# A change to a kernel

A Trainium2 kernel in raw Bass. Each change is traced through the code before it is run; then its result is given, and at the end why.

## The inputs

From the reference program:

~~~python
D_MODEL = 1024
BATCH = 1
SEQ = 256
DEPTH = 1
HEAD_DIM = 64
N_MOBA_HEADS = 6
N_DIL_HEADS = 6
N_MEM_HEADS = 4
N_MEM = 256
MOBA_BLOCK = 256
MOBA_TOPK = 3
MOBA_QCHUNK = 128
DIL_PATTERNS = ((128, 1), (512, 4), (2048, 16))
DIL_BLOCK = 128
D_FF = 2816
CONV_WIDTH = 3
ROPE_THETA = 10000.0
EPS = 1e-6
N_BRANCHES = 3
MOBA_W = N_MOBA_HEADS * HEAD_DIM
DIL_W = N_DIL_HEADS * HEAD_DIM
MEM_W = N_MEM_HEADS * HEAD_DIM
IN_COLS = 3 * MOBA_W + 3 * DIL_W + MEM_W + N_BRANCHES * D_MODEL
DEPTH_2 = 2
CHUNK = 64
Q_BLOCK = 128
LN_EPS = 1e-5
DEEPNORM_ALPHA = (2 * DEPTH_2) ** 0.25
DEEPNORM_BETA = (8 * DEPTH_2) ** -0.25
FFN_RES = 0.5
H_A = 8
HD_A = 64
ROT_A = HD_A // 4
ROPE_THETA_2 = 500000.0
A_W = H_A * 2 * HD_A
H_B = 16
P_B = 64
D_INNER = H_B * P_B
G_B = 2
N_B = 128
CONV_B = 4
CONV_DIM = D_INNER + 2 * G_B * N_B
H_C = 16
HD_C = 64
C_W = H_C * HD_C
N_BRANCH = 3
BR_W = 1024
_SEGMENTS = (A_W, A_W, A_W, D_INNER, CONV_DIM, H_B, C_W, C_W, C_W, N_BRANCH * D_MODEL)
def setup_inputs(seed=0):
    out = dict(first_inputs(seed))
    for name, value in second_inputs(seed + 1).items():
        if name != "x":
            out[name + "_2"] = value
    return out
def setup_inputs(seed=0):
    import zlib
    import numpy as np
    out = dict(_drawn_inputs(seed))
    spreads = {}
    factors = {'mix_norm_g': 8.0,
     'mem_norm_g': 8.0,
     'moba_q_norm_g': 8.0,
     'moba_k_norm_g': 8.0,
     'dil_q_norm_g': 8.0,
     'dil_k_norm_g': 8.0,
     'mem_q_norm_g': 8.0,
     'mem_k_norm_g': 8.0,
     'ffn_norm_g': 3.871,
     'ffn_conv_b': 7.688,
     'gate_bias_2': 8.0,
     'diff_lambda_2': 6.242,
     'diff_subln_g_2': 33.284,
     'ssm_conv_b_2': 8.0,
     'ssm_A_log_2': 27.856,
     'ssm_D_2': 29.426,
     'ssm_norm_g_2': 26.473}
    for name, (base, spread) in spreads.items():
        noise = np.random.default_rng([zlib.crc32(name.encode()), seed]).standard_normal(out[name].shape)
        drawn = base * np.exp(spread * noise) if base else spread * noise
        out[name] = jnp.asarray(drawn.astype(out[name].dtype))
    for name, factor in factors.items():
        out[name] = (out[name] * factor).astype(out[name].dtype)
    return out
~~~

## The kernel

This version passes the check below. Parts that the changes do not touch are left out, as marked.

~~~python
from contextlib import ExitStack
import numpy as np
import concourse.bass as bass
from concourse import mybir
ALU = mybir.AluOpType
ACT = mybir.ActivationFunctionType
F32 = mybir.dt.float32
F32R = mybir.dt.float32r
I32 = mybir.dt.int32
AX_X = mybir.AxisListType.X
P = 128
D = 1024
TOK = 256
T = TOK // P
KD = D // P
FF = 2816
KF = FF // P
FFC = KF // 2
HD = 64
# ... lines 20 to 29 left out
RMS_EPS = 1e-6
# ... lines 31 to 46 left out
N_XBC = 12
# ... lines 48 to 105 left out
class Plan:
# ... lines 107 to 129 left out
    def ffn(self, staged):
        f = {"first": int(staged), "stage": self.stage, "slot0": self.slot, "free0": list(self.free),
# ... lines 132 to 160 left out
def split_later(steps):
    order, moved = list(steps), set()
    for i in range(len(order) - 1):
        if order[i][0] == "split" and i not in moved and order[i + 1][0] not in ("half", "drain", "split"):
            order[i], order[i + 1] = order[i + 1], order[i]
            moved.add(i + 1)
# ... lines 167 to 242 left out
def program(nc, ins, out, decay_rows):
# ... lines 244 to 248 left out
    ffn0 = plan.ffn(False)
# ... lines 250 to 257 left out
    with ctx:
# ... lines 259 to 286 left out
        xhat = vc
# ... lines 288 to 299 left out
        ffn_g = kT[:, 0:4, :].rearrange("p a n -> p (a n)")
# ... lines 301 to 320 left out
        small = sb("small", [P, 256])
# ... lines 322 to 333 left out
        ps = ctx.enter_context(nc.psum_tensor("ps", [P, 8, BANK], F32))
        S0, S1, TB, OB = 4, 5, 6, 7
# ... lines 336 to 339 left out
        ident, ones, after, from_on = (cst(n) for n in ("ident", "ones", "after", "from_on"))
# ... lines 341 to 345 left out
        drained = [sem(f"drained{b}") for b in range(4)]
        multiplied, in_loaded, par1_loaded, par_loaded, rows1_loaded = (sem(n) for n in ("multiplied", "in_loaded", "par1_loaded", "par_loaded", "rows1_loaded"))
        rows_loaded, gb_loaded, rows1_turned, rows_turned, cols_ready = (sem(n) for n in ("rows_loaded", "gb_loaded", "rows1_turned", "rows_turned", "cols_ready"))
        sq_ready, out_done, rows_normed, hat_turned, xT_act = (sem(n) for n in ("sq_ready", "out_done", "rows_normed", "hat_turned", "xT_act"))
        xT_dve, g1_loaded, x_added, conv_begun, conv_tap = (sem(n) for n in ("xT_dve", "g1_loaded", "x_added", "conv_begun", "conv_tap"))
# ... lines 351 to 381 left out
        root_asked, root_done = sem("root_asked"), sem("root_done")
# ... lines 383 to 393 left out
            def link(self, ins):
                self.n += 1
                ins.then_inc(self.sem, 1)
                return self.n
            def sync(self, n=None):
                self.eng.wait_ge(self.sem, self.n if n is None else n)
        block = ctx.enter_context(nc.Block())
        @block.sync
        def _(sp):
# ... lines 403 to 494 left out
            sp.dma_start(ffn_g, ins["ffn_norm_g"][0:1, :].to_broadcast([P, D])).then_inc(g1_loaded, 16)
# ... lines 496 to 499 left out
            ffn_loads(None, ffn0, "w_ffn_up", "w_ffn_down", first_stage)
# ... lines 501 to 555 left out
        def branch1_banks(j):
            return ((0, 1, S0), (S1, TB, OB))[j % 2]
        spread_root, root_diag = conv_s[:, 0, 0:TOK], conv_s[:, 1, 0:TOK]
        def row_root(t, event=0):
            return small[:, 64 + 2 * event + t:65 + 2 * event + t]
# ... lines 561 to 577 left out
        ffns = [ffn0] + [f for layer in layers for f in (layer[0], layer[3])]
# ... lines 579 to 600 left out
        def up_places(f, it, j):
            b = 2 * (j % 2)
            return f["slot0"] + 2 * (j - f["first"]), b, [f["free0"][n] + f["first"] + it for n in (b, b + 1)]
        @block.tensor
        def _(pe):
# ... lines 606 to 757 left out
            def first_rows(f, event, turn):
                for t in range(T):
                    for side, b in enumerate(row_banks(f, t)):
                        pe.wait_ge(drained[b], f["free0"][b])
# ... lines 762 to 772 left out
            def turn_first(f):
                for t in range(T):
                    b = row_banks(f, t)[1]
                    pe.wait_ge(drained[b], f["free0"][b] + 1)
                    for k in range(2):
                        tr = pe.transpose(tiles(OB)[:, k, t * P:(t + 1) * P], conv_s[:, t, k * P:(k + 1) * P], ident)
# ... lines 779 to 825 left out
            def warm(b, n):
                for _ in range(n):
                    pe.matmul(bank(b)[:, P:2 * P], ident, ident, start=True, stop=True)
# ... lines 829 to 852 left out
            warm(3, 3)
            pe.wait_ge(x_loaded[1], 16)
            turn_raw(x, 1)
            warm(3, 3)
# ... lines 857 to 898 left out
            def out1_of(u):
# ... lines 900 to 906 left out
                for m in range(2):
                    for k in range(nt):
                        v = V_COL[p] + HD * m
                        mm = pe.matmul(ps[HD * m:HD * (m + 1), OB, (u % 4) * P:(u % 4 + 1) * P], tok1[:, k, v:v + HD],
# ... lines 911 to 918 left out
                elif step[0] == "conv_rows":
                    conv_rows()
                elif step[0] == "memory":
                    pe.wait_ge(cols_ready, 1)
                    pe.wait_ge(mem_loaded, 2 * 16)
                    for t in range(T):
                        turn_raw(gb, t)
                elif step[0] == "spread":
                    spread()
                elif step[0] == "pair1":
                    pair1(step[1])
                elif step[0] == "score1":
                    score1(step[1])
                elif step[0] == "turn1":
                    turn1(step[1])
                elif step[0] == "out1":
                    out1_of(step[1])
            pe.wait_ge(in_loaded, 16)
            pe.wait_ge(o1_split, PAIRS)
            wait_drained(pe, None, head1[-2])
            for j in range(4):
                s = branch1_slot0 + j
                if j >= 2:
                    pe.wait_ge(branch1_free, j - 1)
                w = block(s, TOK)
                for q in range(HALVES):
                    wait_block(None, s, q)
                    k0 = 0
                    for r, n in enumerate(BRANCH_TILES):
                        for k in range(k0, k0 + n):
                            mm = product(tiles(branch1_banks(j)[r])[:, q, :], [v[:, k, q * P:(q + 1) * P] for v in w],
                                         [a[:, k, :] for a in acts["o1T"]], k == k0, k == k0 + n - 1)
                        k0 += n
                    used(mm, q)
            pe.wait_ge(branch1_free, 3)
# ... lines 954 to 959 stand in the diff
            for L in range(LAYERS):
                ffn1, mix, out2, ffn2 = layers[L]
                def turn_rows():
                    pe.wait_ge(rows_loaded, lap(L, 5 * 16, 5 * 16))
                    pe.wait_ge(drained[3], ffn1["free0"][3] + FFC // 2 + 1)
                    pe.transpose(bank(3)[:, 0:N_ROWS2], rows[0:N_ROWS2, 0, :], ident[0:N_ROWS2, 0:N_ROWS2])
                    pe.transpose(bank(3)[:, P:P + N_CONV2], rows[0:N_CONV2, 1, :], ident[0:N_CONV2, 0:N_CONV2])\
                        .then_inc(rows_turned, 1)
                def dt_rows():
                    pe.wait_ge(dtw_low, L + 1)
                    for k in range(KD):
                        mm = product(ps[0:NH, OB, 0:TOK], [dtw_hi[:, k, :], dtw_lo[:, k, :]], [a[:, k, :] for a in acts["xT"]],
                                     k == 0, k == KD - 1)
                    mm.then_inc(dt_product, 1)
                def dt():
                    pe.wait_ge(dt_copied, L + 1)
                    for t in range(T):
                        tr = pe.transpose(ps[:, TB, t * NH:(t + 1) * NH], dt_row[:, t * P:(t + 1) * P], ident[0:NH, 0:NH])
                    tr.then_inc(dt_ready, 1)
                def cum_rows():
                    pe.wait_ge(dt_done, L + 1)
                    pe.wait_ge(d_masked, lap(L, 2 * DH, 2 * DH))
                    for t in range(T):
                        pe.matmul(ps[0:NH, S0, t * P:(t + 1) * P], dts[:, 4, t * NH:(t + 1) * NH], upto[:, 0:P], start=True, stop=True)
                    pe.matmul(ps[:, S1, 0:NH], after, dts[:, 4, 0:NH], start=True, stop=True).then_inc(cum_ready, 1)
                def cum_cols():
                    pe.wait_ge(cum_copied, L + 1)
                    for t in range(T):
                        tr = pe.transpose(ps[:, S1, (2 + t) * NH:(3 + t) * NH], cum_row[:, t * P:(t + 1) * P], ident[0:NH, 0:NH])
                    tr.then_inc(cum_turned, 1)
                def turn_qk(j):
                    which, hp = j % 2, j // 2
                    src = (qa, ka)[which]
                    wait_drained(pe, L, mix[which + 3 * (hp // 2)])
# ... lines 994 to 1024 left out
                def dout(u):
# ... lines 1026 to 1034 left out
                    for k in range(nt):
                        mm = pe.matmul(ps[:, OB, (u % 4) * P:(u % 4 + 1) * P], wt[:, u % 2, k * P:(k + 1) * P],
# ... lines 1037 to 1121 left out
                def kout(p):
# ... lines 1123 to 1131 left out
                    causal_values(OB, p, vc, [ex[:, m, 0:CAUS] for m in range(2)]).then_inc(s_out, 1)
# ... lines 1133 to 1161 left out
        def _(act):
            chain = Chain(act, act_chain)
# ... lines 1164 to 1197 left out
            def sigmoid(places, done):
                for e in places:
                    chain.link(act.activation(e, e, ACT.Ln, bias=1.0))
                chain.sync()
                for e in places:
                    act.activation(e, e, ACT.Exp, scale=-1.0).then_inc(done, 1)
            def drain_gate1(c, part):
                k = 4 * c.index
                places = [wide[:, k + 2 * j:k + 2 * j + 2, :] for j in range(2)]
                if part in (1, 2):
                    j = part - 1
                    act.wait_ge(drained[2 * c.pair + j], c.need[2 * c.pair + j] + 1)
                    chain.link(act.activation(places[j], places[j], ACT.Exp, scale=-1.0))
                if part == 2:
                    chain.sync()
                    for e in places:
                        ins_ = act.activation(e, e, ACT.Ln, bias=1.0)
                    chain.link(ins_)
                if part == 3:
                    chain.sync()
                    for e in places:
                        act.activation(e, e, ACT.Exp, scale=-1.0).then_inc(gate_ready, 1)
            def drain_gate(L, c, part, bias):
                if part == 0:
                    wait_products(act, L, c)
                if part < 2:
                    for f in range(2):
                        k = 4 * c.index + 2 * part + f
                        ins_ = act.activation(wide[:, k, :], tiles(2 * c.pair + part)[:, f, :], ACT.Exp, scale=-1.0, **bias(k))
                    ins_.then_inc(drained[2 * c.pair + part], 1)
                    return
                places = [wide[:, 4 * c.index + 2 * j:4 * c.index + 2 * j + 2, :] for j in range(2)]
                if part == 2:
                    wait_drained(act, L, c)
                    for e in places:
                        ins_ = act.activation(e, e, ACT.Ln, bias=1.0)
                    chain.link(ins_)
                else:
                    chain.sync()
                    for e in places:
                        act.activation(e, e, ACT.Exp, scale=-1.0).then_inc(gate_ready, 1)
            def square(src, event, t):
                if 2 * event + t:
                    act.wait_ge(sq_ready, 2 * event + t)
# ... lines 1242 to 1248 stand in the diff
                               accum_out=small[:, 70 - n:71 - n]).then_inc(sq_ready, 1)
            def ffn_silu(f, event, base, z):
                norm_highs(event, xT_hi, base, range(1))
                split(None, f["slot0"])
                norm_highs(event, xT_hi, base, range(1, T))
                for b in (1, 3):
                    act.wait_ge(drained[b], f["free0"][b])
                for t in range(T):
                    b = row_banks(f, t)[0]
                    if t < T - 1:
                        act.wait_ge(rows_up, 2 * f["stage_nth"] + 1)
                    else:
                        act.wait_ge(stage_used, 2 * f["stage"] + 1)
                    act.activation(act_s[:, t, 0:TOK], bank(b)[:, 0:TOK], ACT.Silu).then_inc(drained[b], 1)
                    split_half(None, f["slot0"] + 1, t)
                act.wait_ge(first_turned, f["stage_nth"] + 1)
                act.activation(h2_hi[:, 0:2, :], tiles(OB), ACT.Copy).then_inc(h_hi, 1)
                with act.Fori(0, FFC // 2) as it:
                    for j in (1, 2):
                        s, b, free = up_places(f, it, j)
                        split(None, s + HIGHS, it)
                        act.wait_ge(multiplied, s + 1 + it * 4)
                        act.wait_ge(drained[b + 1], free[1])
                        act.activation(act_s[:, j % 2, :], bank(b), ACT.Silu).then_inc(drained[b], 1)
                        split(None, s + 1 + HIGHS, it)
                down_splits(f, z)
            def ffn_conv(f):
                def up(it, js):
                    for j in js:
                        for side in range(2):
                            split(None, f["slot0"] + 2 * j + side + HIGHS, it)
                        act.wait_ge(multiplied, f["slot0"] + 2 * j + 2 + it * 4)
                        if j == 0:
                            act.wait_ge(h_ready, it * 2 + 2)
                        for side, dst in enumerate((act_s, conv_s)):
                            for ft in range(2):
                                tile = it * 4 + (2 * j + ft + side * KF)
                                ins_ = act.activation(
                                    dst[:, j, ft * TOK:(ft + 1) * TOK], tiles(2 * j + side)[:, ft, :], ACT.Identity,
                                    scale=conv1[:, bass.ds(tile + 2 * 2 * KF, 1)],
                                    bias=conv1[:, bass.ds(tile + N_CONV1, 1)])
                        ins_.then_inc(conv_begun, 1)
                        act.wait_ge(drained[2 * j], f["free0"][2 * j] + it + 1)
# ... lines 1292 to 1296 left out
            def raw_highs(event, t, hi):
                act.wait_ge(gain_ready, 1)
                for g in range(2):
                    act.wait_ge(hat_turned, parts_of(event, t, g))
                    for k in range(4):
                        ins_ = act.activation(hi[:, 4 * g + k, t * P:(t + 1) * P], bank(4 + 2 * t + g)[:, k * P:(k + 1) * P], ACT.Copy,
                                              scale=raw_gain(event, 4 * g + k))
# ... lines 1304 to 1325 left out
            def drain_tok(c, part):
# ... lines 1327 to 1330 left out
                for t in range(T):
                    if c.act == "xT":
                        act.wait_ge(root_done, T)
                    else:
                        act.wait_ge(mem_root, 1)
                    act.activation(tok1[:, t, col:col + BANK], bank(2 * c.pair + t), ACT.Copy, scale=row_root(t, int(c.act == "memT")))\
# ... lines 1337 to 1349 left out
            def score1(u):
# ... lines 1351 to 1354 left out
                for m in range(2):
                    ins_ = act.activation(ex[:, u % 2, m * nk:(m + 1) * nk], sm[:, u % 2, m * nk:(m + 1) * nk], ACT.Exp,
                                          scale=-1.0, bias=small[:, at + m:at + m + 1], accum_out=small[:, at + 2 + m:at + 3 + m])
# ... lines 1358 to 1363 left out
            def out1_of(u):
                act.wait_ge(out1_ready, u + 1)
                for place in (o1T, acts["o1T"][0]):
                    ins_ = act.activation(place[:, u // 2, (u % 2) * P:(u % 2 + 1) * P], ps[:, OB, (u % 4) * P:(u % 4 + 1) * P], ACT.Copy)
                ins_.then_inc(out1_copied, 1)
            for step in steps1:
                if step[0] == "memory":
                    memory()
                elif step[0] == "memory_rows":
                    memory_rows()
                elif step[0] == "sines":
                    sines()
                elif step[0] == "drain":
                    if step[1].name == "tok":
                        drain_tok(*step[1:])
                    else:
                        drain_gate1(*step[1:])
                elif step[0] == "split":
                    split_half(None, *step[1:])
                elif step[0] == "pair1":
                    pair1(step[1])
                elif step[0] == "score1":
                    score1(step[1])
                elif step[0] == "turn1":
                    turn1(step[1])
                elif step[0] == "out1":
                    out1_of(step[1])
            for j in range(4):
                split(None, branch1_slot0 + j + HIGHS)
                if j == 3:
                    split(None, out1[0].slot0 + HIGHS)
                act.wait_ge(mixed1, j + 1)
                act.activation(xT_hi[:, 2 * j:2 * j + 2, :], mT[:, 2 * j:2 * j + 2, :], ACT.Copy).then_inc(m_hi, 1)
            for slot in range(out1[0].slot0 + HIGHS + 1, ffn0["slot0"]):
                split(None, slot)
            act.wait_ge(x_added, 1)
            square(x, 2, 0)
            split_half(None, ffn0["slot0"], 0)
            norm_highs(2, xT_hi, 4, range(1))
# ... lines 1403 to 1408 stand in the diff
            act.activation(ones_r, ones, ACT.Copy)
            act.activation(from_on_r, from_on, ACT.Copy).then_inc(sums_ready, 1)
            ffn_conv(ffn0)
            for L in range(LAYERS):
                ffn1, mix, out2, ffn2 = layers[L]
                def drain(c, part):
                    p = c.pair
                    if part and c.name in ("qa", "ka", "va", "zb", "qc", "kc", "vc"):
                        return
                    if c.name in ("qa", "ka"):
                        dst = qa if c.name == "qa" else ka
                        wait_products(act, L, c)
                        for t in range(T):
                            o = dst[:, t, c.index * BANK:(c.index + 1) * BANK].rearrange("p (m d) -> p m d", d=HD)
                            i = bank(2 * p + t).rearrange("p (m d) -> p m d", d=HD)
                            act.activation(o[:, :, 16:HD], i[:, :, 16:HD], ACT.Copy).then_inc(drained[2 * p + t], 1)
                    elif c.name == "va":
                        wait_products(act, L, c)
                        for t in range(T):
                            act.activation(va[:, t, c.index * BANK:(c.index + 1) * BANK], bank(2 * p + t), ACT.Copy)\
                                .then_inc(drained[2 * p + t], 1)
                    elif c.name == "zb":
                        wait_products(act, L, c)
                        if c.index == 0:
                            act.wait_ge(xbc_done, lap(L, 6, 6))
                        else:
                            act.wait_ge(drained[2 * p + 1], c.need[2 * p + 1])
                            wait_drained(act, L, [d for d in mix if d.name == "zb"][0])
                        places = [conv_s[:, j, :] for j in range(2)]
                        for j in range(2):
                            chain.link(act.activation(places[j], bank(2 * p + j), ACT.Exp, scale=-1.0))
                        chain.sync()
                        sigmoid(places, z_exp)
                    elif c.name == "xbc" and part == 0:
# ... lines 1443 to 1445 left out
                        for j in range(2):
                            for f in range(2):
                                k = 4 * c.index + 2 * j + f
                                ins_ = act.activation(conv_s[:, j, f * TOK:(f + 1) * TOK], tiles(2 * p + j)[:, f, :], ACT.Identity,
                                                      scale=cols[:, P + 3 * N_XBC + k:P + 3 * N_XBC + k + 1],
                                                      bias=cols[:, P + 4 * N_XBC + k:P + 4 * N_XBC + k + 1])
                            ins_.then_inc(xbc_begun, 1)
                    elif c.name == "xbc" and part < 3:
                        j = part - 1
                        act.wait_ge(drained[2 * p + j], c.need[2 * p + j] + 1)
                        chain.link(act.activation(act_s[:, j, :], conv_s[:, j, :], ACT.Exp, scale=-1.0))
                        chain.sync()
# ... lines 1458 to 1465 left out
                    elif c.name == "gate":
                        drain_gate(L, c, part, lambda k: {"bias": small[:, 128 + k:129 + k]})
# ... lines 1468 to 1477 left out
                def dt_rows():
                    act.wait_ge(dt_product, L + 1)
                    act.activation(dt_row[:, :], ps[0:NH, OB, 0:TOK], ACT.Copy).then_inc(dt_copied, 1)
                def dt():
                    chain.link(act.activation(dts[:, 5, 0:NH], bcast[:, 272:288], ACT.Exp))
                    act.wait_ge(lam_arg, lap(L, 1, 1))
                    act.activation(small[:, 162:164], small[:, 160:162], ACT.Exp).then_inc(lam_exp, 1)
                    act.wait_ge(dt_arg, lap(L, 1, 1))
                    chain.link(act.activation(dts[:, 2, :], dts[:, 1, :], ACT.Exp, scale=-1.0))
                    chain.sync()
                    act.activation(dts[:, 3, :], dts[:, 2, :], ACT.Ln, bias=1.0).then_inc(dt_log, 1)
# ... lines 1489 to 1495 left out
                def dscore(u):
# ... lines 1497 to 1500 left out
                    for m in range(2):
                        ins_ = act.activation(ex[:, u % 2, m * nk:(m + 1) * nk], sm[:, u % 2, m * nk:(m + 1) * nk], ACT.Exp,
                                              scale=-1.0, bias=small[:, at + m:at + m + 1], accum_out=small[:, at + 2 + m:at + 3 + m])
# ... lines 1504 to 1510 left out
                def dout(u):
# ... lines 1512 to 1514 left out
                    o = ps[:, OB, (u % 4) * P:(u % 4 + 1) * P]
                    act.activation(oA[:, u % 2, (u // 2) * P:(u // 2 + 1) * P], o, ACT.Copy)
                    n = 184 + (u % 2) * DH + u // 2
                    act.activation(act_j[:, :], o, ACT.Square, accum_out=small[:, n:n + 1]).then_inc(d_sq, 1)
                def turn_oa(j):
# ... lines 1520 to 1522 left out
                    for place in (qT, kT_r):
                        ins_ = act.activation(place[:, 2 * j:2 * j + 2, :], tiles(TB + j % 2), ACT.Copy, scale=small[:, 166:167])
                    ins_.then_inc(oa_copied, 1)
                def sdecay(p):
                    for u in (2 * p, 2 * p + 1):
                        act.wait_ge(seg_built, lap(L, u + 1, NH))
                        act.activation(decay_of(u), decay_of(u), ACT.Exp).then_inc(seg_exp, 1)
# ... lines 1530 to 1532 left out
                def snorm(g):
# ... lines 1534 to 1536 left out
                    chain.link(act.activation(r, ps[:, TB + g, 0:TOK], ACT.Ln, scale=1.0 / (4 * P), bias=cst("ln_eps")))
                    chain.sync()
                    act.activation(r, r, ACT.Exp, scale=-0.5).then_inc(y_root, 1)
# ... lines 1540 to 1542 left out
                def kscore(p):
                    for u in (2 * p, 2 * p + 1):
                        b = soft4[:, u % 4, :]
                        act.wait_ge(s_abs, lap(L, u + 1, NH))
                        chain.link(act.activation(b, b, ACT.Exp, scale=-1.0))
                    chain.sync()
                    for u in (2 * p, 2 * p + 1):
                        b = soft4[:, u % 4, :]
                        act.activation(b, b, ACT.Ln, bias=1.0).then_inc(s_log, 1)
# ... lines 1552 to 1557 left out
                def ksum(p):
                    act.wait_ge(s_arg, lap(L, 2 * p + 2, NH))
                    for u in (2 * p, 2 * p + 1):
# ... lines 1561 to 1565 left out
                        act.activation(ex[:, u % 2, 0:CAUS], stick_of(u), ACT.Exp).then_inc(s_exp, 1)
                def kout(p):
                    act.wait_ge(s_out, lap(L, p + 1, NH // 2))
                    for place in (qcT, kcT_r):
                        ins_ = act.activation(place[:, p, :], ps[:, OB, 0:TOK], ACT.Copy)
# ... lines 1571 to 1600 left out
        def _(dve):
            chain = Chain(dve, dve_chain)
            link, sync = chain.link, chain.sync
            roots = [0]
            def ask(ins_):
                ins_.then_inc(root_asked, 1)
                roots[0] += 1
                return roots[0]
            def ask_root(ins_):
                dve.wait_ge(root_done, ask(ins_))
# ... lines 1611 to 1642 left out
            def rms_tile(src, dst, gain, event, t):
                r = small[:, 64 + 2 * event + t:65 + 2 * event + t]
                dve.wait_ge(sq_ready, 2 * event + t + 1)
                ask_root(dve.tensor_scalar(r, r, 1.0 / D, RMS_EPS, ALU.mult, ALU.add))
                rms_scale(src, dst, gain, t, r)
            def rms_scale(src, dst, gain, t, r):
                for g in range(2):
                    n = slice(g * BANK, (g + 1) * BANK)
                    dve.scalar_tensor_tensor(dst[:, t, n], src[:, t, n], r, gain[:, n], ALU.mult, ALU.mult).then_inc(rows_normed, 1)
            def ffn_mul(f, z):
                for t in range(T):
                    a, b = row_banks(f, t)
                    dve.wait_ge(drained[a], f["free0"][a] + 1)
# ... lines 1656 to 1662 left out
                low(h2_lo[:, 0:2, :], tiles(OB), h2_hi[:, 0:2, :]).then_inc(h_lo, 1)
# ... lines 1664 to 1676 left out
            def ffn_conv(f):
                def up(it, js):
                    for j in js:
# ... lines 1680 to 1682 left out
                        for tap in (1, 0):
# ... lines 1684 to 1686 left out
                            for side, dst in enumerate((act_s, conv_s)):
                                for ft in range(2):
                                    tile = it * 4 + (2 * j + ft + side * KF)
                                    o = dst[:, j, ft * TOK + s:(ft + 1) * TOK]
                                    ins_ = dve.scalar_tensor_tensor(
                                        o, tiles(2 * j + side)[:, ft, 0:TOK - s],
                                        conv1[:, bass.ds(tile + tap * 2 * KF, 1)], o, ALU.mult, ALU.add)
# ... lines 1694 to 1698 left out
                        dve.wait_ge(drained[2 * j + 1], f["free0"][2 * j + 1] + it + 1)
# ... lines 1700 to 1708 left out
            def first_roots():
                for t in range(T):
                    r = row_root(t)
                    dve.wait_ge(sq_ready, t + 1)
                    ask_root(dve.tensor_scalar(r, r, 1.0 / D, RMS_EPS, ALU.mult, ALU.add))
# ... lines 1714 to 1720 left out
            def raw_lows(event, t, hi, lo):
                for g in range(2):
                    dve.wait_ge(xT_act, parts_of(event, t, g))
                    for k in range(4):
                        h = hi[:, 4 * g + k, t * P:(t + 1) * P]
                        ins_ = dve.scalar_tensor_tensor(lo[:, 4 * g + k, t * P:(t + 1) * P], bank(4 + 2 * t + g)[:, k * P:(k + 1) * P],
# ... lines 1727 to 1741 left out
            def angles():
                dve.wait_ge(pos_loaded, 2 * 16)
                posf, ang, turns, red = small[:, 80:82], kcT[:, 6, 0:64], kcT[:, 6, 64:128], kcT[:, 7, 0:128]
# ... lines 1745 to 1749 left out
                link(dve.tensor_scalar(turns, ang, float(1 / (2 * np.pi)), 12582912.0, ALU.mult, ALU.add))
# ... lines 1751 to 1756 left out
                for c in (c1, c2, c3):
                    link(dve.scalar_tensor_tensor(ang, turns, -c, ang, ALU.mult, ALU.add))
# ... lines 1759 to 1762 left out
                link(dve.tensor_scalar(red[:, 64:128], ang, halfpi, None, ALU.add))
# ... lines 1764 to 1766 left out
                link(dve.tensor_tensor(red[:, 64:128], red[:, 64:128], turns, ALU.add))
# ... lines 1768 to 1770 left out
            def memory_rows():
                dve.wait_ge(mem_loaded, 2 * 16)
                for t in range(T):
                    r = row_root(t, 1)
                    dve.wait_ge(sq_ready, 2 + t + 1)
                    mem_asked[0] = ask(dve.tensor_scalar(r, r, 1.0 / D, RMS_EPS, ALU.mult, ALU.add))
            def memory():
                dve.wait_ge(root_done, mem_asked[0])
# ... lines 1779 to 1799 left out
            def norm1(n, t):
# ... lines 1801 to 1804 left out
                r = small[:, 84:84 + heads]
# ... lines 1806 to 1808 left out
                link(dve.tensor_reduce(r, squares1(n, t).rearrange("p (h d) -> p h d", d=HD), AX_X, ALU.add))
                sync()
                root_at = ask(dve.tensor_scalar(r, r, HD * RMS_EPS, None, ALU.add))
                if turned:
# ... lines 1813 to 1817 left out
                    link(dve.tensor_tensor(turn, turn, rx, ALU.add))
# ... lines 1819 to 1821 left out
                dve.wait_ge(root_done, root_at)
# ... lines 1823 to 1837 left out
            def peak(L, u, nk, per, masked, peak_):
                at = (u % 4) * 16
                dve.wait_ge(masked, lap(L, u + 1, per))
                dve.tensor_reduce(small[:, at:at + 2], sm[:, u % 2, 0:2 * nk].rearrange("p (m k) -> p m k", k=nk), AX_X, ALU.min).then_inc(peak_, 1)
            def score1(u):
# ... lines 1843 to 1848 left out
                if p < 6:
                    m = cst("moba_far" if p < 3 else "dil_far")[:, P * qt:P * qt + nk]
                    dve.scalar_tensor_tensor(o, i, -SCALE, m.unsqueeze(1).to_broadcast([P, 2, nk]), ALU.mult, ALU.add).then_inc(masked1, 1)
# ... lines 1852 to 1854 left out
            def weigh1(u):
                nk, at = keys1(u), (u % 4) * 16
                dve.wait_ge(exp1, u + 1)
                link(dve.reciprocal(small[:, at + 4:at + 6], small[:, at + 2:at + 4]))
                sync()
                for m in range(2):
                    e = ex[:, u % 2, m * nk:(m + 1) * nk]
                    ins_ = dve.tensor_scalar(e, e, small[:, at + 4 + m:at + 5 + m], None, ALU.mult)
# ... lines 1863 to 1883 left out
            for j in range(4):
# ... lines 1885 to 1891 left out
                for r in range(3):
                    e = wide[:, 8 * r + 2 * j:8 * r + 2 * j + 2, :].rearrange("p a n -> p (a n)")
                    ins_ = dve.tensor_tensor(parts[r], bank(b[r]), e, ALU.mult)
# ... lines 1895 to 1898 left out
                link(dve.tensor_tensor(parts[0], parts[0], parts[1], ALU.add))
                sync()
                dve.wait_ge(branch1_free, j + 1)
                dve.tensor_tensor(parts[0], parts[0], parts[2], ALU.add).then_inc(mixed1, 1)
                if j < 3:
                    split(None, branch1_slot0 + j + HIGHS)
                if j == 3:
                    split_half(None, out1[0].slot0 + HIGHS, 0)
                dve.wait_ge(m_hi, j + 1)
                k = slice(2 * j, 2 * j + 2)
                low(mT_lo[:, k, :], mT[:, k, :], xT_hi[:, k, :]).then_inc(m_split, 1)
            split_half(None, out1[0].slot0 + HIGHS, 1)
            for slot in range(out1[0].slot0 + HIGHS + 1, ffn0["slot0"]):
                split(None, slot)
            pairs_of_out, pairs_of_out2 = ({c.index: c.pair for c in o} for o in outs[:2])
            def added(t, n, source, s):
                xv = x[:, t, n * BANK:(n + 1) * BANK]
                return dve.scalar_tensor_tensor(xv, bank(source), s, xv, ALU.mult, ALU.add)
            def wait_down(f, t, n):
                if t < T - 1 or n == 0:
                    dve.wait_ge(tile_done, 3 * f["nth"] + 2 * t + n + 1)
                else:
                    dve.wait_ge(multiplied, f["down0"] + FFC)
            def wait_out(out_, t, n):
                if t == 0:
                    dve.wait_ge(out_done, 2 * outs.index(out_) + n + 1)
                else:
                    dve.wait_ge(multiplied, out_[n].slots[1] + 1)
            def add_out1(t, n):
                wait_out(out1, t, n)
                b = 2 * pairs_of_out[n] + t
                added(t, n, b, 1.0).then_inc(drained[b], 1)
                dve.wait_ge(drained[b], ffn0["free0"][b])
            dve.wait_ge(g1_loaded, 16)
            dve.wait_ge(in_loaded, 16)
            for n in range(2):
                add_out1(0, n)
            dve.sem_inc(x_added, 1)
            rms_tile(x, xhat, ffn_g, 2, 0)
            add_out1(1, 0)
# ... lines 1939 to 1952 stand in the diff
            for t in range(T):
                for n in range(2):
                    wait_down(ffn0, t, n)
                    added(t, n, DOWN + 2 * n + t, 1.0).then_inc(rows_normed, 1)
                if t == 0:
                    norm_lows(3, t, xT_hi, xT_lo, 0)
            split_half(None, layers[0][0]["slot0"], 0)
            norm_lows(3, 1, xT_hi, xT_lo, 0)
            split_half(None, layers[0][0]["slot0"], 1)
            for L in range(LAYERS):
                ffn1, mix, out2, ffn2 = layers[L]
                def layer_norm(k, wait_part, s, of_bank, banks_free=None, next_slot=None):
                    event = norm_event(L, k)
                    base = 4 if k == 1 else 0
                    dve.wait_ge(gb_loaded, 2 * 16 * (3 * L + k + 1))
                    last = (L, k) == (LAST, 2)
                    def part(t, n):
                        wait_part(t, n)
                        b = of_bank(t, n)
                        ins_ = added(t, n, b, s)
                        if banks_free is None:
                            link(ins_)
                            sync()
                        else:
                            ins_.then_inc(drained[b], 1)
                            dve.wait_ge(drained[b], banks_free[b])
                        link(dve.bn_stats(stats[:, t, 6 * n:6 * n + 6], x[:, t, n * BANK:(n + 1) * BANK]))
                    def spread(t):
                        v = small[:, 96 + 4 * t:100 + 4 * t]
                        sync()
                        dve.memset(small[:, 250:251], 0.0)
                        link(dve.bn_aggr(v[:, 0:2], stats[:, t, :]))
                        sync()
                        return ask(dve.tensor_scalar(v[:, 2:3], v[:, 1:2], LN_EPS / ALPHA ** 2, None, ALU.add))
                    def affine(t, root_at):
                        v = small[:, 96 + 4 * t:100 + 4 * t]
# ... lines 1989 to 1991 left out
                        dve.wait_ge(root_done, root_at)
                        for g, p_ in enumerate(parts):
                            sync(done[g])
                            dve.scalar_tensor_tensor(p_, p_, v[:, 2:3], gb[:, 1, g * BANK:(g + 1) * BANK], ALU.mult, ALU.add).then_inc(rows_normed, 1)
# ... lines 1996 to 2009 left out
                def turn_rows():
# ... lines 2011 to 2015 left out
                    dve.tensor_scalar(small[:, 128:152], cols[:, g:g + 24], -1.0, None, ALU.mult).then_inc(cols_ready, 1)
                def drain(c, part):
# ... lines 2018 to 2020 left out
                    if c.name in ("qa", "ka") and part < T:
# ... lines 2022 to 2024 left out
                        for t in (part,):
# ... lines 2026 to 2035 left out
                            dve.tensor_tensor(o[:, :, 0:16], a, r, ALU.add).then_inc(drained[2 * p + t], 1)
# ... lines 2037 to 2041 left out
                    elif c.name == "xbc" and part < 2:
                        j = part
                        dve.wait_ge(xbc_begun, lap(L, 2 * c.index + j + 1, 6))
                        for s in (1, 2, 3):
                            for f in range(2):
                                k = P + (3 - s) * N_XBC + 4 * c.index + 2 * j + f
                                o = conv_s[:, j, f * TOK + s:(f + 1) * TOK]
                                ins_ = dve.scalar_tensor_tensor(o, tiles(2 * p + j)[:, f, 0:TOK - s], cols[:, k:k + 1], o, ALU.mult, ALU.add)
# ... lines 2050 to 2066 left out
                    elif c.name == "branch" and (part == 0 or c.r < 2 and part == 1):
# ... lines 2068 to 2071 left out
                        for j in range(2) if c.r == 2 else (part,):
# ... lines 2073 to 2077 left out
                            if c.r:
                                dve.wait_ge(drained[b], c.need[b] + 1)
                                ins_ = dve.tensor_tensor(m, m, conv_s[:, j, :], ALU.add)
# ... lines 2081 to 2095 left out
                def dt():
# ... lines 2097 to 2101 left out
                    dve.tensor_reduce(small[:, 160:162], pr, AX_X, ALU.add).then_inc(lam_arg, 1)
                    link(dve.tensor_copy(small[:, 168:170], const[:, bass.ds(L * 2 + CONST["lam"][0], 2)]))
                    sync()
                    dve.wait_ge(lam_exp, lap(L, 1, 1))
                    link(dve.tensor_tensor(small[:, 164:165], small[:, 163:164], small[:, 162:163], ALU.subtract))
                    link(dve.tensor_scalar(small[:, 166:167], cols[:, ROWS2["subln"]:ROWS2["subln"] + 1], small[:, 169:170], None, ALU.mult))
                    sync()
                    dve.tensor_tensor(small[:, 165:166], small[:, 164:165], small[:, 168:169], ALU.subtract).then_inc(lam_ready, 1)
                    for m in range(2):
                        link(dve.tensor_copy(small[HD * m:HD * (m + 1), 168 + 32:176 + 32], bcast[HD * m:HD * (m + 1), 288 + m:304:2]))
# ... lines 2112 to 2114 left out
                    link(dve.tensor_tensor(two(0), ps[:, TB, 0:T * NH].rearrange("p (t h) -> p t h", t=T), over_t(bcast[:, 256:272]), ALU.add))
# ... lines 2116 to 2118 left out
                    link(dve.scalar_tensor_tensor(dts[:, 2, :], dts[:, 0, :], 0.0, dts[:, 3, :], ALU.max, ALU.add))
# ... lines 2120 to 2130 left out
                def turn_qk(j):
                    if j % 2:
                        dve.wait_ge(k_turned, lap(L, j // 2 + 1, 4))
                        dve.tensor_copy(kT[:, j - 1:j + 1, :], tiles(OB)).then_inc(k_copied, 1)
                def dscore(u):
# ... lines 2136 to 2143 left out
                    dve.scalar_tensor_tensor(o, i, -SCALE, m, ALU.mult, ALU.add).then_inc(d_masked, 1)
                    peak(L, u, nk, 2 * DH, d_masked, d_peak)
                def dweigh(u):
# ... lines 2147 to 2151 left out
                    link(dve.reciprocal(small[:, at + 4:at + 6], small[:, at + 2:at + 4]))
                    sync()
                    link(dve.tensor_scalar(e0, e0, small[:, at + 4:at + 5], None, ALU.mult))
                    link(dve.tensor_tensor(small[:, at + 6:at + 7], small[:, at + 5:at + 6], small[:, 165:166], ALU.mult))
                    sync()
                    dve.scalar_tensor_tensor(e0, e1, small[:, at + 6:at + 7], e0, ALU.mult, ALU.add).then_inc(d_w, 1)
                def dnorm(_):
                    r = small[:, 184:184 + 2 * DH]
                    dve.wait_ge(d_sq, lap(L, 2 * DH, 2 * DH))
                    ask_root(dve.tensor_scalar(r, r, 1.0 / P, LN_EPS, ALU.mult, ALU.add))
# ... lines 2162 to 2185 left out
                def sout(p):
                    dve.wait_ge(y_ready, lap(L, p + 1, NH // 2))
                    d = small[:, 200 + p:201 + p]
                    s = sm[:, p % 2, 0:TOK]
                    link(dve.scalar_tensor_tensor(s, xbc[:, p, :], d, ps[:, TB + p % 2, 0:TOK], ALU.mult, ALU.add))
                    sync()
                    dve.tensor_tensor(zT[:, p, :], s, zT[:, p, :], ALU.mult).then_inc(y_gated, 1)
                def ysum(g):
                    dve.wait_ge(y_sq, lap(L, g + 1, 2))
                    y = y_squares(g)
                    link(dve.tensor_tensor(y[:, 0:BANK], y[:, 0:BANK], y[:, BANK:2 * BANK], ALU.add))
                    sync()
                    dve.tensor_tensor(y[:, 0:TOK], y[:, 0:TOK], y[:, TOK:BANK], ALU.add).then_inc(y_added, 1)
                def snorm(g):
                    dve.wait_ge(y_root, lap(L, g + 1, 2))
                    r = sm[:, g, 0:TOK]
                    for k in range(4 * g, 4 * g + 4):
                        w = cols[:, ROWS2["norm"] + k:ROWS2["norm"] + k + 1]
                        ins_ = dve.scalar_tensor_tensor(zT[:, k, :], zT[:, k, :], w, r, ALU.mult, ALU.mult)
                    ins_.then_inc(o_b, 1)
                def kscore(p):
# ... lines 2207 to 2212 left out
                    for u in (2 * p, 2 * p + 1):
                        dve.scalar_tensor_tensor(stick_of(u), ps[:, S0 + u % 2, 0:CAUS], SCALE, cst("strict_neg"), ALU.mult, ALU.add).then_inc(s_masked, 1)
# ... lines 2215 to 2218 left out
                def ksoft(p):
                    for u in (2 * p, 2 * p + 1):
                        dve.wait_ge(s_log, lap(L, u + 1, NH))
                        b = soft4[:, u % 4, :]
                        dve.scalar_tensor_tensor(b, stick_of(u), 0.0, b, ALU.max, ALU.add).then_inc(s_soft, 1)
# ... lines 2224 to 2243 left out
                    elif step[0] == "cum_cols":
                        cum_cols()
                    elif step[0] == "stage":
                        stage_half(ffn2["stage"], 0, step[1])
                    elif step[0] == "split":
                        split_half(L, *step[1:])
                    elif step[0] in attention:
                        attention[step[0]](*step[1:])
                split_half(L, out2[0].slots[1], 0)
                merged_lows(1)
                split_half(L, out2[0].slots[1], 1)
                split(L, out2[1].slots[1])
                stage_split(ffn2["stage"], 1)
                layer_norm(1, lambda t, n: wait_out(out2, t, n), 1 / ALPHA, lambda t, n: 2 * pairs_of_out2[n] + t, out2[1].after, ffn2["slot0"])
                ffn_mul(ffn2, layers[L + 1][0]["stage"] if L < LAST else None)
                layer_norm(2, lambda t, n: wait_down(ffn2, t, n), FFN_RES / ALPHA, lambda t, n: DOWN + 2 * n + t,
                           next_slot=layers[L + 1][0]["slot0"] if L < LAST else None)
        @block.gpsimd
        def _(pool):
            roots = [0]
            def root(a):
                roots[0] += 1
                pool.wait_ge(root_asked, roots[0])
                n = a.shape[-1]
                pool.tensor_tensor(a, a, cst("minus_half").to_broadcast([P, n]), ALU.pow).then_inc(root_done, 1)
            def layer_root():
                for t in range(T):
                    root(small[:, 98 + 4 * t:99 + 4 * t])
            pool.wait_ge(first_loaded, 16)
            for t in range(T):
                root(small[:, 64 + t:65 + t])
            for step in steps1:
                if step[0] == "memory_rows":
                    for t in range(T):
# ... lines 2278 to 2285 stand in the diff
                    pool.dma_start(act_s[:, p % 2, :], decay_rows[L:L + 1, 2 * p:2 * p + 2, :].rearrange("l h n -> l (h n)").to_broadcast([P, 2 * TOK]))\
                        .then_inc(decay_loaded[p % 2], 16)
                def cum_rows():
                    pool.wait_ge(cum_copied, L + 1)
                    pool.dma_start(decay_rows[L], cum_row[:, :]).then_inc(row_stored, 16)
                def cum_cols():
                    pool.wait_ge(row_stored, 16 * (L + 1))
                    pool.wait_ge(xbc_done, lap(L, 6, 6))
                    for p in range(2):
                        load_decay(p)
                def sdecay(p):
                    if p == 0:
                        pool.wait_ge(cum_done, L + 1)
                        pool.wait_ge(d_turned, lap(L, 2 * DH, 2 * DH))
                    elif p == 1:
                        pool.wait_ge(oa_turned, lap(L, 4, 4))
                    else:
                        pool.wait_ge(y_ready, lap(L, p - 1, NH // 2))
                    pool.wait_ge(decay_loaded[p % 2], 16 * (NH // 4 * L + p // 2 + 1))
                    for m in range(2):
                        u = 2 * p + m
                        e, row = decay_of(u), act_s[:, p % 2, m * TOK:(m + 1) * TOK]
                        pool.tensor_scalar(e[:, 0:P], row[:, 0:P], cum_of(u, 0), 0.0, ALU.subtract, ALU.min)
                        pool.tensor_scalar(e[:, P:TOK], row[:, P:TOK], rem_of(u), None, ALU.add)
                        pool.tensor_scalar(e[:, TOK:CAUS], row[:, P:TOK], cum_of(u, 1), 0.0, ALU.subtract, ALU.min).then_inc(seg_built, 1)
                    if p + 2 < NH // 2:
                        pool.wait_ge(seg_built, lap(L, 2 * p + 2, NH))
                        load_decay(p + 2)
                for step in mixed[L]:
                    if step[0] == "sdecay":
                        sdecay(step[1])
                    elif step[0] == "cum_rows":
                        cum_rows()
                    elif step[0] == "cum_cols":
                        cum_cols()
                    elif step[0] == "dnorm":
                        root(small[:, 184:184 + 2 * DH])
# ... lines 2323 to 2346 left out
~~~

## The check

Each version is built for the chip and then run in the instruction-level simulator with its race detector on. The run must end, and the outputs must be finite and agree with the reference within bounds. A version can fail by a data race, a semaphore race, a deadlock, NaN or inf, wrong values, a read of memory that it has not written, or a refusal by the build. The simulator fills memory that was never written with NaN and refuses most reads of bytes that still belong to an earlier tile.

## Change 1, to the kernel above

~~~diff
--- before.py
+++ after.py
@@ -954,6 +954,8 @@
             out_rows(None, out1, 0, lambda: turn_tile(2, xhat, 0))
             warm(OB, 14)
             turn_tile(2, xhat, 1)
+            pe.wait_ge(drained[0], ffn0["free0"][0])
+            warm(0, 4)
             ups(ffn0, 2, None)
             downs(ffn0, lambda: turn_tile(3, x, 0, 0))
             pe.wait_ge(sums_ready, 1)
@@ -1242,7 +1244,7 @@
                 act.activation(wide[:, 4:8, :].rearrange("p a n -> p (a n)"), src[:, t, :], ACT.Square,
                                accum_out=small[:, 64 + 2 * event + t:65 + 2 * event + t]).then_inc(sq_ready, 1)
             def square_half(n):
-                act.wait_ge(x_added, 2 + n)
+                act.wait_ge(x_added, 2 + 2 * n)
                 act.wait_ge(sq_ready, 5 + n)
                 c = slice(n * BANK, (n + 1) * BANK)
                 act.activation(wide[:, 4:8, :].rearrange("p a n -> p (a n)")[:, c], x[:, 1, c], ACT.Square, scale=D ** -0.5,
@@ -1403,6 +1405,10 @@
             square_half(0)
             split_half(None, ffn0["slot0"], 1)
             square_half(1)
+            act.wait_ge(sq_ready, 7)
+            chain.link(act.activation(small[:, 69:70], small[:, 69:70], ACT.Ln, bias=small[:, 71:72]))
+            chain.sync()
+            act.activation(small[:, 69:70], small[:, 69:70], ACT.Exp, scale=-0.5).then_inc(sq_ready, 1)
             norm_highs(2, xT_hi, 4, range(1, T))
             split(None, ffn0["slot0"] + 1)
             act.wait_ge(in_loaded, 16)
@@ -1939,14 +1945,13 @@
             dve.sem_inc(x_added, 1)
             split_half(None, ffn0["slot0"], 0)
             norm_lows(2, 0, xT_hi, xT_lo)
+            dve.wait_ge(sq_ready, 6)
+            dve.tensor_scalar(small[:, 71:72], small[:, 70:71], RMS_EPS, None, ALU.add).then_inc(x_added, 1)
             add_out1(1, 1)
             dve.sem_inc(x_added, 1)
-            r = small[:, 69:70]
-            dve.wait_ge(sq_ready, 7)
-            root_at = ask(dve.tensor_scalar(r, r, small[:, 70:71], RMS_EPS, ALU.add, ALU.add))
             split_half(None, ffn0["slot0"], 1)
-            dve.wait_ge(root_done, root_at)
-            rms_scale(x, xhat, ffn_g, 1, r)
+            dve.wait_ge(sq_ready, 8)
+            rms_scale(x, xhat, ffn_g, 1, small[:, 69:70])
             norm_lows(2, 1, xT_hi, xT_lo)
             split(None, ffn0["slot0"] + 1)
             ffn_conv(ffn0)
@@ -2278,8 +2283,7 @@
                         root(small[:, 66 + t:67 + t])
                 elif step[0] == "drain" and step[1].name == "tok" and step[2] % 2 == 0:
                     root(small[:, 84:84 + NORMED[step[1].index][1]])
-            for t in range(T):
-                root(small[:, 64 + 4 + t:65 + 4 + t])
+            root(small[:, 68:69])
             for L in range(LAYERS):
                 layer_root()
                 def load_decay(p):
~~~

### Trace

1. Hunks in order.
   - PE: after `turn_tile(2, xhat, 1)`, a wait on `drained[0]` and `warm(0, 4)`, four matmuls into bank 0, columns 128 to 255.
   - ACT `square_half`: the `x_added` wait becomes `2 + 2 * n`, so 2 and 4.
   - ACT: a wait for `sq_ready` 7, an in-place Ln on `small` column 69 with bias column 71, then an in-place Exp incrementing `sq_ready`.
   - DVE: a wait for `sq_ready` 6, a `tensor_scalar` from column 70 to 71 incrementing `x_added`, the `ask` removed, a wait for `sq_ready` 8.
   - Pool: two `root` calls become one, on column 68.

2. `x_added` by hand. DVE gives 1 by `dve.sem_inc(x_added, 1)` after `add_out1(0, *)`, then 2 by the `sem_inc` after `add_out1(1, 0)`. The new `tensor_scalar` gives 3, and the `sem_inc` after `add_out1(1, 1)` gives 4. The printed ACT waits are 1 (before `square(x, 2, 0)`), 2 and 4. With the old `2 + n`, the second half would have been let through at 3, before its add. The new `2 + 2 * n` prevents that. Waits on `x_added` in lines left out cannot be seen.

3. Can different increments meet the wait at 2 or at 4? The increment to 3 sits behind `dve.wait_ge(sq_ready, 6)`. That value needs `square_half(0)`, which itself waited for 2, so the third increment cannot stand in for the second. The value 4 needs all four increments in any order, so an early `sem_inc` overtaking the `tensor_scalar`'s completion could not satisfy it alone. No printed wait asks for 3. Both waits are unambiguous.

4. `sq_ready` by hand. `square(x, 2, 0)` waits for 2*2+0 = 4 and makes 5. `square_half(0)` waits for 5 and makes 6, writing column 70-0 = 70. `square_half(1)` waits for 6 and makes 7, writing column 69. The Exp makes 8. `rms_tile(x, xhat, ffn_g, 2, 0)` waits for 5, the new DVE waits are 6 and 8, and ACT's own is 7. All these increments come from ACT, each ordered by a wait on the one before: the Exp follows the wait for 7. Would a later event be upset by the extra count? The printed code after it uses `bn_stats` for the layer norms, and event 3 turns `x` directly (`turn_tile(3, x, 0, 0)`) with no square printed.

5. Are the bytes ordered? Column 70: ACT writes it with `accum_out`, and DVE reads it after `sq_ready` 6. Column 71: DVE writes it and the increment is attached to that instruction. ACT has waited for `x_added` 4 inside `square_half(1)` before the Ln, so the bias is written by then. Column 69: the accumulator write carries the increment to 7, and ACT waits for 7 before the Ln. Then `chain.sync()` stands between Ln and Exp, and DVE reads after 8. The ACT and DVE accesses are therefore all joined by waits, which matters because the Trainium skill's VectorE page says that a same-engine read-after-write through a `[P,1]` statistic is read stale without a semaphore, ScalarE accumulator outputs included. Other use of column 71: `row_root(t, 3)` would name it, but the printed calls use events 0 and 1, and `rms_tile` is printed with event 2, t 0. The nearest other printed columns are 80 and 84.

6. Is there a cycle from DVE's wait for 6 standing ahead of `add_out1(1, 1)`? ACT's order is `square(x, 2, 0)`, `split_half(..., 0)`, `norm_highs(2, ..., range(1))`, `square_half(0)`. The last needs `x_added` 2, which DVE already gave, and `sq_ready` 5. `norm_highs` needs PE's transposes of `xhat` tile 0, whose rows DVE wrote in `rms_tile`. DVE's own `norm_lows(2, 0, ...)` just before the new wait already depends on those transposes. So `square_half(0)` follows without `add_out1(1, 1)`. Next, ACT runs `split_half(..., 1)`, whose body is left out, and waits for `x_added` 4. DVE does `tensor_scalar`, `add_out1(1, 1)`, `sem_inc`. The add waits on `multiplied` from PE's `out_rows`, which stands ahead of `turn_tile(2, xhat, 1)`. DVE's `split_half(..., 1)` pairs with an ACT half issued before `square_half(1)`. Then 7, Ln, Exp, 8 and `rms_scale` follow. PE in `turn_tile(2, xhat, 1)` waits for those rows. The chain runs forward only.

7. Values. The squares use `scale=D ** -0.5`, so each half gives its sum divided by 1024. Column 71 = first half + 1e-6, and Ln(column 69 + column 71) times -0.5 through Exp gives (mean + eps)^-0.5. That is what the removed `ask` and Pool's `pow` with `minus_half` gave. Is the replacement accurate enough? The skill's ScalarE page reports exp off by up to 165 ULP, about 2e-5 relative, on one row factor, and `snorm` in the kernel already forms its root by this Ln and Exp pair. A loss beyond the check's bound is unlikely. Operands: `activation` with a `[P,1]` bias pointer appears in `score1`, and `tensor_scalar` with an immediate and None is used elsewhere.

8. Pool counts. `ask` on DVE loses one call (row 1), and Pool loses one `root` (column 69). The remaining `root(small[:, 68:69])` is 64+4+0, the column `rms_tile` asks for. Both sides count in Python (`roots[0]`), so later `root_asked` and `root_done` values stay matched. ACT's printed `root_done` wait is T, for the first rows, earlier. The removed `dve.wait_ge(root_done, root_at)` guarded only column 69, now guarded by `sq_ready` 8.

9. Bank 0. `pe.wait_ge(drained[0], ffn0["free0"][0])`: DVE's `add_out1` increments `drained[b]` with b = 2*pair+t, and itself waits for `drained[b] >= ffn0["free0"][b]`. Bank 0 is t = 0, so it is reached in the first two adds, before `rms_tile`, and PE cannot hang on it. The later adds read odd banks (t = 1), so no reader is in bank 0 during `warm`. The event 2 turns are drained from upper banks: base 4 is passed to `norm_highs`, and the `raw_highs` helper shows `bank(4 + 2 * t + g)`. After that `ups(ffn0, ...)` writes bank 0 from the same engine. The skill's PSUM page says matmuls start and complete in program order. `warm` uses start and stop both True, so no group stays open for the next one to break, provided `ups` starts its own; that line is left out. The only other candidate is a drain of bank 0 by ffn0, which follows PE's later products.

10. Chain accounting on ACT: `chain.link` raises `n` and `chain.sync()` waits for that same `n`, so one additional link shifts every later target equally.

11. Forecast: the version should pass. The riskiest new access is the Ln's bias read of `small` column 71 across engines. It is closed by `act.wait_ge(x_added, 2 + 2 * n)` with n = 1, which cannot be met before the `tensor_scalar` has completed. What remains open is unseen use of column 71 or of `x_added` in the parts left out.

Verdict before the run: it passes the check (chance of passing: 86 in 100).

### Result

The version passed the check. It also gave the right result on a Trainium2 chip.

## Why change 1 passed

A near version failed with a data race:

~~~text
PsumBankConflict: PSUM bank conflict (core 0): Activation READ(ps) and the earlier PE WRITE(ps) both use PSUM bank 7, partitions 0-31, and nothing orders them: the earlier instruction is PE instruction #1397 and engine Activation is only synchronized with PE instructions through #1393.
Prior Instruction I-2473 :  PE Matmult out=[dt.float32@ps_set+3712:[[4096, 128], [1, 128]]] in=[dt.float32@const_set:[[1766, 128], [1, 128]], dt.float32@const_set:[[1766, 128], [1, 128]]] start_tensor_calc=True stop_tensor_calc=True tile_size=(128, 128) tile_position=(0, 0) 
[cut]
~~~

From that version to this one:

~~~diff
--- before.py
+++ after.py
@@ -955,5 +955,6 @@
             warm(OB, 14)
             turn_tile(2, xhat, 1)
-            warm(OB, 4)
+            pe.wait_ge(drained[0], ffn0["free0"][0])
+            warm(0, 4)
             ups(ffn0, 2, None)
             downs(ffn0, lambda: turn_tile(3, x, 0, 0))
~~~

The easiest place to break is the bank that the four new warm-up matmuls write. They follow `turn_tile(2, xhat, 1)`, whose results ACT then reads in `norm_highs(2, xT_hi, 4, range(1, T))`. By the pattern `bank(4 + 2 * t + g)`, tile 1 lies in banks 6 and 7.

The near version wrote `warm(OB, 4)`, and `OB` is 7. The message shows it: `ps_set+3712` is 7*512 + 128, the slice `bank(b)[:, P:2 * P]`. An Activation read of bank 7 is synchronized with PE only through #1393, while the write is #1397. The reader is likely `norm_highs`, which the message does not name.

This version writes bank 0 with `warm(0, 4)`. Its reader was `added(t, n, b, 1.0).then_inc(drained[b], 1)` with t = 0, and `pe.wait_ge(drained[0], ffn0["free0"][0])` waits until that read is done. Later adds use t = 1, hence odd banks.

The rule comes from the message, and the skill's PSUM page agrees: two engines may not use one bank and quadrant unordered, even at different columns. The earlier `warm(OB, 14)` stands before the tile 1 turn.

The trace in hindsight. The forecast was right. Step 9 decided it: it found the bank 0 reader, quoted the `drained[0]` wait and placed the turned tile in the upper banks. The closing step ranked the column 71 bias read as riskier; the near version's run points to the warm-up bank instead.

Step 5 is false in "The nearest other printed columns are 80 and 84": column 68, the root of tile 0, is three columns away. No overlap with 71 follows.

Step 6 rested on the unprinted bodies of `split_half`, `norm_lows` and `turn_tile`, and step 9 on the unprinted `ups` and on a sibling helper for the banks. The passing run settles unseen conflicts over column 71 or `x_added` for the check, and the chip result was right.

To carry over. When warm-up matmuls are added after a transpose, check that their bank is not one the transpose just filled for another engine to read, and that a wait covers the chosen bank's last reader.
